# A change to a kernel

A Trainium2 kernel in raw Bass. Each change is traced through the code before it is run; then its result is given, and at the end why.

## The inputs

From the reference program:

~~~python
D_MODEL = 1024
BATCH = 1
SEQ = 256
DEPTH = 1
HEAD_DIM = 128
HEADS_PER_GROUP = 4
ATTN_GROUPS = ((128, 1), (512, 4), (2048, 16))
N_ATTN_GROUPS = len(ATTN_GROUPS)
ATTN_HEADS = HEADS_PER_GROUP * N_ATTN_GROUPS
ATTN_QK_WIDTH = ATTN_HEADS * HEAD_DIM
ATTN_OUT_WIDTH = HEADS_PER_GROUP * HEAD_DIM
BLOCK = 128
ROPE_THETA = 500000.0
ROPE_DIM = HEAD_DIM // 4
SSM_WIDTH = 512
SSM_GROUP = 16
SSM_GROUPS = SSM_WIDTH // SSM_GROUP
SSM_STATE = 64
DT_MIN = 0.001
DT_MAX = 0.1
D_FF = -(-8 * D_MODEL // (3 * 256)) * 256
PLE_DIM = 256
EPS = 1e-6
IN_WIDTH = 3 * ATTN_QK_WIDTH + SSM_WIDTH + 2 * D_MODEL
DEPTH_2 = 2
GRID_W = 64
CTX_LEN = 256
N_MIXERS = 4
Q_BLOCK = 128
ROPE_THETA_2 = 10000.0
NORM_EPS = 1e-6
CONV_WIDTH = 31
CONV_PAD = CONV_WIDTH // 2
GQA_HEADS = 16
GQA_KV_HEADS = 4
GQA_GROUP = GQA_HEADS // GQA_KV_HEADS
GQA_HEAD_DIM = D_MODEL // GQA_HEADS
POOL_WINDOWS = (2, 4, 8, 16)
POOL_GROUP = D_MODEL // len(POOL_WINDOWS)
MLA_HEADS = 16
MLA_NOPE = 64
MLA_V = 64
def setup_inputs(seed=0):
    out = dict(first_inputs(seed))
    for name, value in second_inputs(seed + 1).items():
        if name != "x":
            out[name + "_2"] = value
    return out
def setup_inputs(seed=0):
    import zlib
    import numpy as np
    out = dict(_drawn_inputs(seed))
    spreads = {}
    factors = {'g_mix': 3.822,
     'a_re': 8.0,
     'a_im': 3.353,
     'log_dt': 3.443,
     'b_re': 4.783,
     'b_im': 4.719,
     'c_re': 4.659,
     'c_im': 4.687,
     'ctx_2': 4.027,
     'norm1_g_2': 5.177,
     'conv_b_dw_2': 8.0,
     'conv_ln_g_2': 5.015,
     'conv_ln_b_2': 8.0,
     'gqa_q_norm_2': 8.0,
     'gqa_k_norm_2': 8.0}
    for name, (base, spread) in spreads.items():
        noise = np.random.default_rng([zlib.crc32(name.encode()), seed]).standard_normal(out[name].shape)
        drawn = base * np.exp(spread * noise) if base else spread * noise
        out[name] = __import__('jax').numpy.asarray(drawn.astype(out[name].dtype))
    for name, factor in factors.items():
        out[name] = (out[name] * factor).astype(out[name].dtype)
    return out
~~~

## The kernel

This version passes the check below. Parts that the changes do not touch are left out, as marked.

~~~python
from contextlib import ExitStack
import numpy as np
import concourse.bass as bass
from concourse import mybir
ALU = mybir.AluOpType
ACT = mybir.ActivationFunctionType
F32 = mybir.dt.float32
F32R = mybir.dt.float32r
I32 = mybir.dt.int32
AX_X = mybir.AxisListType.X
P = 128
TR = 8
D = 1024
KD = D // P
T1 = 256
HD = 128
NHG = 4
# ... lines 18 to 52 left out
def each_block(eng, phase, body, roll=True):
    b0, n = FIRST[phase], COUNT[phase]
    l = 0
    while l < n:
        if roll and l >= 4 and (b0 + l) % 4 == 0 and n - l >= 8:
            quads = (n - l - 1) // 4
            with eng.Fori(0, quads) as i:
                for k in range(4):
                    body(Pos(b0 + l + k, l + k, i))
            l += 4 * quads
# ... lines 63 to 74 stand in the diff
CW = sum(w for _, w in CONSTS)
def program(nc, I, out):
    ctx = ExitStack()
    with ctx:
        def sb(name, shape, dt=F32):
# ... lines 80 to 85 left out
        ahi = sb("ahi", [P, 4096], F32R)
        alo = sb("alo", [P, 4096], F32R)
        X = sb("X", [P, 2, KD, T1])
        cst = sb("cst", [P, CW])
        C = {}
        at = 0
        for name, w in CONSTS:
            C[name] = cst[:, at:at + w]
            at += w
        rope = sb("rope", [P, 2, T1])
        rstd = sb("rstd", [P, 512])
        sp = sb("sp", [P, 24, 16])
        mods = sb("mods", [P, 2, MODS, 2])
        amul = sb("amul", [P, 8, 2])
        scc = sb("scc", [P, 46])
        stat = sb("stat", [P, 64])
        modrow = rstd[:, :].rearrange("p (r w) -> p r w", r=2)
        A = sb("A", [P, 22016])
        def area(start, n):
            return A[:, start:start + n]
        o = 0
        q_s = area(o, 3072).rearrange("p (h t) -> p h t", h=12); o += 3072
        k_s = area(o, 3072).rearrange("p (h t) -> p h t", h=12); o += 3072
        v_s = area(o, 3072).rearrange("p (a w) -> p a w", a=2); o += 3072
        u_s = area(o, 1024).rearrange("p (c t) -> p c t", c=4); o += 1024
        GATES = o
# ... lines 112 to 130 left out
        assert o <= 22016, o
# ... lines 132 to 142 left out
        hid1 = area(0, DFF // P * T1)
# ... lines 144 to 149 left out
        UPW = T1 + 30
        upad = area(0, 16 * UPW).rearrange("p (c s t) -> p c s t", c=KD, s=2)
        cacc = area(16 * UPW, 4096).rearrange("p (c s t) -> p c s t", c=KD, s=2)
        SB2 = 16 * UPW + 4096
        wdw = area(SB2, KD * 31).rearrange("p (c j) -> p c j", c=KD)
        sgc = area(SB2 + 248, 1024).rearrange("p (r w) -> p r w", r=2)
        ctp = area(SB2 + 248 + 1024, 1024).rearrange("p (r w) -> p r w", r=2)
        mean_s = area(SB2 + 2296, 512)
        csq = area(SB2 + 2808, 2048).rearrange("p (r w) -> p r w", r=4)
        diag = area(14336, 1024).rearrange("p (r w) -> p r w", r=8)
        assert SB2 + 2808 + 2048 <= 14336
        modraw1 = area(15872, 6144).rearrange("p (r w) -> p r w", r=6)
        qg = area(0, 2048).rearrange("p (c t) -> p c t", c=8)
        kg = area(2048, 1024).rearrange("p (c t) -> p c t", c=2)
        vg = area(3072, 1024).rearrange("p (a w) -> p a w", a=4)
        gtab = area(17408, 512).rearrange("p (s t) -> p s t", s=2)
        gt1 = area(4608, 1024).rearrange("p (r w) -> p r w", r=2)
        gt2 = area(5632, 1024).rearrange("p (r w) -> p r w", r=2)
        gsq = area(6656, 3072)
        pg = area(9728, 2048).rearrange("p (r a w) -> p r a w", r=2, a=2)
        ptg = area(11776, 2048).rearrange("p (r w) -> p r w", r=2)
        pb = [ctx.enter_context(nc.psum_tensor(f"bank{n}", [P, 512], F32)) for n in range(8)]
# ... lines 172 to 179 left out
        modrow_ready = sem("modrow_ready")
# ... lines 181 to 200 left out
        dch = sem("dve_chain")
# ... lines 202 to 250 left out
        cp_used = sem("conv_product_used")
        conv_pool = sem("conv_pool")
        conv_dve = sem("conv_dve")
# ... lines 254 to 261 left out
        lstd_ready = sem("ln_std_ready")
# ... lines 263 to 277 left out
        def cols(w, lo, n, kn=KD):
# ... lines 279 to 315 left out
        def _(sync):
            def load(phase, p):
                if p.b is not None and (p.least >= 4 or FIRST[phase] >= 4):
                    sync.wait_ge(wlo_ready, p.b - 3)
                src = source(phase, p)
                dst = raw[:, p.k, :].rearrange("p (c m) -> p c m", c=src.shape[1])
                sync.dma_start(dst, src).then_inc(landed[p.k], 16)
            def load_mod(layer, t):
                ring_, landed_ = (modraw1, modraw1_landed) if layer else (modraw, modraw_landed)
                n = len(landed_)
                if t >= n:
                    sync.wait_ge(modraw_used, layer * HALVES + t - n + 1)
# ... lines 328 to 374 left out
        SUM_BANK = [7, 7, 0, 0, 7, 7, 7]
# ... lines 376 to 390 left out
        def sums(pe, r):
            for u in range(NU[r]):
                pe.wait_ge(sq_ready, NBASE[r] + u + 1)
                s = flat(SQ_AT[r], u)
                if NU[r] == 4:
                    pe.matmul(pb[SUM_BANK[r]][:, 0:256], C["ones"], s[:, 0:256], start=(u == 0), stop=False)
                    mm = pe.matmul(pb[SUM_BANK[r]][:, 0:256], C["ones"], s[:, 256:512], start=False, stop=(u == 3))
                else:
                    mm = pe.matmul(pb[SUM_BANK[r]][:, :], C["ones"], s, start=(u == 0), stop=(u == 7))
                mm.then_inc(sq_used, 1)
        def std(act, r):
            w = 256 if NU[r] == 4 else 512
            act.wait_ge(sq_used, NBASE[r + 1])
            act.activation(rstd[:, 0:w], pb[SUM_BANK[r]][:, 0:w], ACT.Sqrt, scale=1.0 / D, bias=epsb).then_inc(std_ready, 1)
        def hi_parts(act, r):
            for u in range(NU[r]):
                act.wait_ge(n_ready, NBASE[r] + u + 1)
                act.activation(ahi[:, 512 * u:512 * u + 512], flat(NB_AT[r], u), ACT.Copy).then_inc(nhi_ready, 1)
        def lo_parts(pool, r):
            for u in range(NU[r]):
                pool.wait_ge(nhi_ready, NBASE[r] - 4 * (r > 2) + u + 1)
                pool.tensor_tensor(alo[:, 512 * u:512 * u + 512], flat(NB_AT[r], u),
                                   ahi[:, 512 * u:512 * u + 512].bitcast(F32), ALU.subtract).then_inc(nlo_ready, 1)
        def wait_norm(pe, r, kc=None):
            n = NU[r] if kc is None else (kc // 2 + 1 if NU[r] == 4 else kc + 1)
# ... lines 416 to 420 left out
        ROT_BANK = [0, 1, 0, 5, 4, 7]
# ... lines 422 to 424 left out
        def _(act):
# ... lines 426 to 430 left out
            def hi(p_b, q, k):
# ... lines 432 to 434 left out
                act.activation(whi[:, k % 2, :], raw[:, kk, :], ACT.Copy).then_inc(whi_ready, 1)
# ... lines 436 to 441 left out
            for b in range(2):
# ... lines 443 to 446 left out
                act.activation(whi[:, b, :], raw[:, b, :], ACT.Copy).then_inc(whi_ready, 1)
# ... lines 448 to 450 left out
            act.activation(scc[:, 0:16], C["cc"], ACT.Sigmoid).then_inc(scc_ready, 1)
# ... lines 452 to 466 left out
            def attention_exp(n):
# ... lines 468 to 471 left out
                act.activation(pr[:, n % 2, 0:w], sm[:, 0:w], ACT.Exp, bias=stat[:, n:n + 1],
                               accum_out=stat[:, 8 + n:9 + n]).then_inc(exp_done, 1)
            def attention_pt(n):
# ... lines 475 to 477 left out
                for kt in range(1 + n % 2):
                    c = act.activation(pt[:, 384 * kt:384 * kt + 384], pb[2 + kt][:, 0:384], ACT.Copy)
                c.then_inc(pt_ready, 1)
            def attention_out(n):
                c0 = 2048 + 256 * (n // 2) + 128 * (n % 2)
                act.wait_ge(o_done, n + 1)
                act.activation(ahi[:, c0:c0 + 128], pb[6][:, 0:128], ACT.Copy).then_inc(ohi_ready, 1)
# ... lines 485 to 495 left out
            def yhi(c):
                act.wait_ge(gelu_ready, c + 1)
                act.activation(ahi[:, 3072 + 256 * c:3328 + 256 * c], u_s[:, c, :], ACT.Copy).then_inc(yhi_ready, 1)
            def mod_rows(layer, m):
                n = 6 * layer + m
                act.wait_ge(modraw_used, HALVES * layer + KD * (m + 1))
                if m >= 2:
                    act.wait_ge(mod_turned, n - 1)
                bank = pb[2 + m % 2] if layer else pb[7]
                act.activation(modrow[:, m % 2, :], bank[:, 0:256], ACT.Copy).then_inc(modrow_ready, 1)
            for l in range(28):
                p = Pos(l, l)
                if l % 4 == 2 and l > 2:
                    mod_rows(0, (l - 6) // 4)
                attention_early(l - GATE0)
                ahead(p)
                bank = pb[l % 2][:, :].rearrange("p (a t) -> p a t", a=2)
                act.wait_ge(block_done, p.b + 1)
                if l < Q0:
                    act.activation(u_s[:, 2 * l:2 * l + 2, :], bank, ACT.Copy).then_inc(evac["in"], 1)
                    if l == 1:
                        rotary_sines()
                elif l < K0:
                    act.activation(q_s[:, 2 * (l - Q0):2 * (l - Q0) + 2, :], bank, ACT.Copy).then_inc(evac["in"], 1)
                elif l < V0:
                    act.activation(k_s[:, 2 * (l - K0):2 * (l - K0) + 2, :], bank, ACT.Copy).then_inc(evac["in"], 1)
                elif l < GATE0:
                    if l == V0:
                        act.wait_ge(ct_ready, 1)
                    act.activation(v_s[:, :, 256 * (l - V0):256 * (l - V0) + 256], bank, ACT.Copy)\
                       .then_inc(evac["in"], 1)
                else:
                    if l == GATE0:
                        act.wait_ge(y_done, NTILE)
                    act.activation(gates[:, 2 * (l - GATE0):2 * (l - GATE0) + 2, :], bank, ACT.Tanh, scale=0.5)\
# ... lines 531 to 553 left out
            for j in range(2):
                act.wait_ge(mix_ready, j + 1)
                for s in range(2):
                    act.activation(ahi[:, 1024 * j + 512 * s:1024 * j + 512 * s + 512],
                                   mix[:, 1024 * j + 512 * s:1024 * j + 512 * s + 512], ACT.Copy)\
# ... lines 559 to 573 left out
            def hidden_hi(l, base, total, w, h, at, l_static):
# ... lines 575 to 579 left out
                act.activation(ahi[:, at + w * s:at + w * s + w], h[:, bass.ds(w * (l + 2), w)], ACT.Copy)\
# ... lines 581 to 595 left out
            act.activation(ahi[:, 3584:4096], pin, ACT.Copy).then_inc(phi_ready, 1)
            for u in range(4):
                act.wait_ge(evac["down"], u + 1)
                act.activation(ahi[:, 512 * u:512 * u + 512].rearrange("p (a t) -> p a t", a=2),
                               X[:, 0, 2 * u:2 * u + 2, :], ACT.Copy).then_inc(xhi_ready, 1)
            last_ahead("down")
            ph[0] = "ple"
            for l in range(5):
# ... lines 604 to 606 left out
                if l == 0:
                    for s in range(4):
                        c = act.activation(plep[:, 512 * s:512 * s + 512], pb[s][:, :], ACT.Copy)
# ... lines 610 to 612 left out
            squares(act, 2, lambda u: [(evac["ple"], u + 1)])
            std(act, 2)
            last_ahead("ple")
            squares(act, 3, lambda u: [(n_ready, NBASE[3]), (ctx_landed, 16)])
            std(act, 3)
# ... lines 618 to 624 stand in the diff
                act.activation(diag[:, i % 8, :], C["ident"], ACT.Copy,
                               scale=wdw[:, CONV_PE[i // TAPS], i % TAPS:i % TAPS + 1]).then_inc(diag_ready, 1)
            def convolved(n):
                c = CONV_PE[n]
                act.wait_ge(tap_done, TAPS * (n + 1))
# ... lines 630 to 650 stand in the diff
                if p.least % 2:
                    act.wait_ge(block_done, p.b + 1)
                    for m in range(2):
                        n = p.l - 1 + m
                        if n >= 2:
# ... lines 656 to 660 left out
            for i in range(len(CONV_PE) * TAPS):
# ... lines 662 to 669 left out
            for u in range(KD):
# ... lines 671 to 673 left out
                act.activation(csq[:, u % 4, :], cacc[:, u, :, :].rearrange("p s t -> p (s t)"), ACT.Square)\
                   .then_inc(vsq_ready, 1)
            act.wait_ge(vsum_done, KD)
            act.activation(rstd[:, :], pb[6][:, :], ACT.Sqrt, scale=1.0 / D, bias=epsb).then_inc(lstd_ready, 1)
            for u in range(KD):
                act.wait_ge(lnx_ready, u + 1)
                act.activation(csq[:, u % 4, :], cacc[:, u, :, :].rearrange("p s t -> p (s t)"), ACT.Sigmoid)\
                   .then_inc(lns_ready, 1)
                if u >= 1:
                    v = u - 1
                    act.wait_ge(lny_ready, v + 1)
                    act.activation(ahi[:, 512 * v:512 * v + 512], cacc[:, v, :, :].rearrange("p s t -> p (s t)"),
                                   ACT.Copy).then_inc(lnhi_ready, 1)
            act.wait_ge(lny_ready, KD)
            act.activation(ahi[:, 512 * 7:4096], cacc[:, 7, :, :].rearrange("p s t -> p (s t)"),
                           ACT.Copy).then_inc(lnhi_ready, 1)
# ... lines 690 to 693 left out
            def relus(p):
# ... lines 695 to 697 left out
                for m in range(1 if one else 2):
                    if one:
                        n, w = p.l, 32 + p.l
                        par, src = (p.least % 2), pb[p.k]
                        first = p.least < 2
                    else:
                        n, w = p.l * 2 + m, p.l * 2 + m
                        par, src = m, pb[2 * p.k + m]
# ... lines 706 to 708 left out
                    act.activation(rl[:, par, :], src[:, :], ACT.Relu).then_inc(relu_ready, 1)
# ... lines 710 to 736 left out
            def head_std(e):
                n = UNITS[e]
                act.wait_ge(gq_ms, e + 1)
                act.activation(gsq[:, 512 * n:512 * n + 512], pb[MS_BANK[e]][:, :], ACT.Sqrt, scale=1.0 / 64,
                               bias=epsb).then_inc(gq_std, 1)
            ph[0] = "qkv"
            for l in range(7):
# ... lines 744 to 749 left out
                if l == 0:
                    for m in range(2):
                        c = act.activation(kg[:, m, :], pb[m][:, :], ACT.Copy)
                elif l == 1:
# ... lines 754 to 764 left out
            def gexp(h):
                for qt in range(2):
# ... lines 767 to 769 left out
                    act.activation(pg[:, h % 2, qt, :], pb[2 * (h % 2) + qt][:, :], ACT.Exp,
                                   bias=stat[:, 16 + 2 * (h % 2) + qt:17 + 2 * (h % 2) + qt], scale=0.125,
# ... lines 772 to 802 left out
        def _(dve):
# ... lines 804 to 871 left out
            dve.tensor_tensor(scc[:, 0:16], scc[:, 0:16], C["cc"], ALU.mult).then_inc(silu_ready, 1)
# ... lines 873 to 934 left out
            def rotate(n):
                t = q_s if n < 6 else k_s
                m = n % 6
                part = t[0:32, 2 * m:2 * m + 2, :]
# ... lines 939 to 945 left out
                dve.tensor_tensor(part, part, rotb, ALU.add).then_inc(roped, 1)
# ... lines 947 to 979 left out
            def store_mods(layer):
                dve.wait_ge(mod_turned, 6 * layer + 6)
# ... lines 982 to 1030 left out
            for j in range(4):
                dve.wait_ge(mixhi_ready, j + 1)
                dve.tensor_tensor(alo[:, 512 * j:512 * j + 512], mix[:, 512 * j:512 * j + 512],
                                  ahi[:, 512 * j:512 * j + 512].bitcast(F32), ALU.subtract).then_inc(mixlo_ready, 1)
# ... lines 1035 to 1047 left out
            def add_to_x(name, p, bank):
                dve.wait_ge(block_done, p.b + 1)
                xu = X[:, 0, 2 * p.l:2 * p.l + 2, :]
                dve.tensor_tensor(xu, xu, bank[:, :].rearrange("p (a t) -> p a t", a=2), ALU.add)\
# ... lines 1052 to 1054 left out
            norm_gain(1, C["gffn"], None)
# ... lines 1056 to 1077 left out
            for u in range(4):
                dve.wait_ge(xhi_ready, u + 1)
                dve.tensor_tensor(alo[:, 512 * u:512 * u + 512].rearrange("p (a t) -> p a t", a=2),
                                  X[:, 0, 2 * u:2 * u + 2, :],
                                  ahi[:, 512 * u:512 * u + 512].bitcast(F32).rearrange("p (a t) -> p a t", a=2),
# ... lines 1083 to 1096 left out
            norm_gain(2, C["gfinal"], None)
            def modulate_amul(layer, s, g):
                sc = mods[:, layer, 8 * s:8 * s + 8, :]
                gb = g.unsqueeze(2).broadcast_to([P, 8, 2])
                link(dve.scalar_tensor_tensor(amul[:, :, :], sc, 1.0, gb, ALU.add, ALU.mult))
            def norm_mod(r, layer, shift, g):
                modulate_amul(layer, shift + 1, g)
                reciprocal_std(r)
                rs = rstd[:, :].rearrange("p (s t) -> p s t", s=2)
                nb0 = NBASE[r] - 4 * (r > 2)
                for u in range(NU[r]):
# ... lines 1108 to 1110 left out
                    if NU[r] == 8:
                        link(dve.tensor_tensor(nb, X[:, :, u, :], rs, ALU.mult))
                        for s in range(2):
                            i = dve.tensor_scalar(nb[:, s, :], nb[:, s, :], amul[:, u, s:s + 1],
                                                  mods[:, layer, 8 * shift + u, s:s + 1], ALU.mult, ALU.add)
                    else:
                        link(dve.tensor_tensor(nb, X[:, 0, 2 * u:2 * u + 2, :],
                                               rstd[:, 0:256].unsqueeze(1).broadcast_to([P, 2, T1]), ALU.mult))
                        for a in range(2):
                            c = 2 * u + a
                            i = dve.tensor_scalar(nb[:, a, :], nb[:, a, :], amul[:, c, 0:1],
                                                  mods[:, layer, 8 * shift + c, 0:1], ALU.mult, ALU.add)
                    i.then_inc(n_ready, 1)
# ... lines 1124 to 1135 stand in the diff
                        dve.wait_ge(u_ready, c + 1)
                        link(dve.tensor_scalar(acc, src, wdw[:, c, 0:1], C["convb"][:, c:c + 1], ALU.mult, ALU.add))
                    elif j < 30:
                        link(dve.scalar_tensor_tensor(acc, src, wdw[:, c, j:j + 1], acc, ALU.mult, ALU.add))
                    else:
                        dve.scalar_tensor_tensor(acc, src, wdw[:, c, j:j + 1], acc, ALU.mult, ALU.add)\
                           .then_inc(conv_dve, 1)
            def dve_pw1(p):
                if p.least % 2:
                    for m in range(2):
                        c = p.l - 1 + m
                        dve.wait_ge(sig_ready, 15 + c + 1)
                        dve.tensor_tensor(upad[:, c, :, 15:15 + T1],
# ... lines 1149 to 1157 left out
            for u in range(KD):
                cu = cacc[:, u, :, :].rearrange("p s t -> p (s t)")
                dve.tensor_tensor(cu, cu, mean_s, ALU.subtract).then_inc(cen_ready, 1)
            dve.wait_ge(lstd_ready, 1)
            link(dve.reciprocal(rstd[:, :], rstd[:, :]))
            for u in range(KD):
                cu = cacc[:, u, :, :].rearrange("p s t -> p (s t)")
                link(dve.tensor_tensor(cu, cu, rstd[:, :], ALU.mult))
                dve.tensor_scalar(cu, cu, C["lng"][:, u:u + 1], C["lnb"][:, u:u + 1], ALU.mult, ALU.add)\
                   .then_inc(lnx_ready, 1)
                if u >= 1:
                    v = u - 1
                    cv = cacc[:, v, :, :].rearrange("p s t -> p (s t)")
                    dve.wait_ge(lns_ready, v + 1)
                    dve.tensor_tensor(cv, cv, csq[:, v % 4, :], ALU.mult).then_inc(lny_ready, 1)
            cv = cacc[:, 7, :, :].rearrange("p s t -> p (s t)")
            dve.wait_ge(lns_ready, 8)
            dve.tensor_tensor(cv, cv, csq[:, 3, :], ALU.mult).then_inc(lny_ready, 1)
            def gated_add(layer, gate, c, s, src):
                xs = X[:, s, c, :]
                return dve.scalar_tensor_tensor(xs, src, mods[:, layer, 8 * gate + c, s:s + 1], xs,
# ... lines 1179 to 1190 left out
            norm_mod(4, 0, 3, C["g2"][:, 0:8])
# ... lines 1192 to 1203 left out
            norm_mod(5, 1, 0, C["g1"][:, 8:16])
            last_ahead("ff2a")
            ph[0] = "qkv"
            def head_norm(e):
# ... lines 1208 to 1211 left out
                g = C["qn"] if n < 4 else C["kn"]
                dve.scalar_tensor_tensor(x, x, g, rs, ALU.mult, ALU.mult).then_inc(gq_n, 1)
            def head_rotate(e):
                n = UNITS[e]
                x = area(512 * n, 512)
                if n < 4:
                    part = x.rearrange("p (a t) -> p a t", a=2)
                    rot = pb[ROT_BANK[e]][:, :].rearrange("p (a t) -> p a t", a=2)
                    cb, sbb = (gtab[:, s, :].unsqueeze(1).broadcast_to([P, 2, T1]) for s in range(2))
                    a, b = (t[:, n % 2, :].rearrange("p (a t) -> p a t", a=2) for t in (gt1, gt2))
                else:
                    part, rot = x[:, 0:256], pb[ROT_BANK[e]][:, 0:256]
# ... lines 1224 to 1229 left out
                link(dve.tensor_tensor(a, part, cb, ALU.mult))
                dve.tensor_tensor(part, a, b, ALU.add).then_inc(gq_ready, 1)
# ... lines 1232 to 1254 left out
            def glo(h):
# ... lines 1256 to 1258 left out
                dve.tensor_tensor(alo[l0:l0 + 64, c0:c0 + 256], pb[6 + h % 2][l0:l0 + 64, 0:256],
                                  ahi[l0:l0 + 64, c0:c0 + 256].bitcast(F32), ALU.subtract).then_inc(olo_ready, 1)
# ... lines 1261 to 1277 left out
            norm_mod(6, 1, 3, C["g2"][:, 8:16])
# ... lines 1279 to 1288 left out
        def _(pool):
# ... lines 1290 to 1308 left out
            def tables(g, part):
                if g >= 2 and part == 0:
                    pool.wait_ge(g_ready, 2 * g - 2)
                for n in (range(6), range(6, 8))[part]:
# ... lines 1313 to 1327 left out
            def turn_forward(j):
                s, jj = j // 2 % 2, j % 2
                cb, sbb = (tab[:, s, k, jj, :].unsqueeze(1).broadcast_to([P, 2, T1]) for k in range(2))
# ... lines 1331 to 1345 left out
            for c in range(4):
                pool.wait_ge(yhi_ready, c + 1)
                pool.tensor_tensor(alo[:, 3072 + 256 * c:3328 + 256 * c], u_s[:, c, :],
                                   ahi[:, 3072 + 256 * c:3328 + 256 * c].bitcast(F32), ALU.subtract)\
# ... lines 1350 to 1355 left out
            def hidden_lo(n, count, w, h, at):
                for l in range(count):
                    s = l % 4
                    pool.wait_ge(hhi_ready, n + l + 1)
                    pool.tensor_tensor(alo[:, at + w * s:at + w * s + w], h[:, w * l:w * l + w],
                                       ahi[:, at + w * s:at + w * s + w].bitcast(F32), ALU.subtract)\
                        .then_inc(hlo_ready, 1)
            hidden_lo(0, 11, 512, hid1, 2048)
            pool.wait_ge(phi_ready, 1)
            pool.tensor_tensor(alo[:, 3584:4096], pin, ahi[:, 3584:4096].bitcast(F32), ALU.subtract)\
                .then_inc(plo_ready, 1)
            pool.wait_ge(evac["ple"], 4)
# ... lines 1368 to 1382 stand in the diff
                pool.tensor_tensor(alo[:, 512 * u:512 * u + 512], cacc[:, u, :, :].rearrange("p s t -> p (s t)"),
                                   ahi[:, 512 * u:512 * u + 512].bitcast(F32), ALU.subtract).then_inc(lnlo_ready, 1)
            lo_parts(pool, 4)
            def squares_of(n, count):
                with pool.Fori(0, count // 2) as i:
# ... lines 1388 to 1398 left out
        def _(pe):
            def three(out_, w_hi, w_lo, a_hi, a_lo, start, stop, **kw):
                pe.matmul(out_, w_hi, a_hi, start=start, stop=False, **kw)
                pe.matmul(out_, w_hi, a_lo, start=False, stop=False, **kw)
                return pe.matmul(out_, w_lo, a_hi, start=False, stop=stop, **kw)
            def tiles(p, kn):
                w = BLK // kn
                return (t[:, p.k % 2, :].rearrange("p (c m) -> p c m", c=kn) for t in (whi, wlo)), w
# ... lines 1407 to 1419 stand in the diff
                (wh, wl), _ = tiles(p, KD)
                for a in range(na):
                    for c in range(KD):
                        x0 = t * c + P * a
                        bank = pb[(p.l % 2 if na == 2 else 2 + a // 2)]
                        mm = three(bank[:, 256 * (a % 2):256 * (a % 2) + 256], ahi[:, x0:x0 + P], alo[:, x0:x0 + P],
                                   wh[:, c, :], wl[:, c, :], c == 0, c == KD - 1)
                mm.then_inc(block_done, 1)
            def row_block(p, at, t, last, bank0=0):
                pe.wait_ge(wlo_ready, p.b + 1)
                (wh, wl), _ = tiles(p, 2)
                s = at + 2 * t * (p.least % 4)
                per = 512 // t
                for c, m in ([(c, m) for m in range(8) for c in range(2)] if last else
                             [(c, m) for c in range(2) for m in range(8)]):
                    o_ = pb[bank0 + m // per][:, t * (m % per):t * (m % per) + t]
                    mm = three(o_, wh[:, c, P * m:P * m + P], wl[:, c, P * m:P * m + P],
                               ahi[:, s + t * c:s + t * c + t], alo[:, s + t * c:s + t * c + t],
                               p.least == 0 and c == 0 and m % per == 0, last and c == 1,
                               skip_group_check=True)
                    if last and c == 1 and m % per == per - 1 and m < 7:
                        mm.then_inc(bank_done, 1)
                mm.then_inc(block_done, 1)
            def half(bank, m):
                return pb[bank][:, 256 * m:256 * m + 256]
            def mod_piece(layer, t):
                m, c = divmod(t, KD)
                bank = pb[2 + m % 2] if layer else pb[7]
                ring_, landed_ = (modraw1, modraw1_landed) if layer else (modraw, modraw_landed)
                r, k = divmod(t, len(landed_))
                if c == 0 and m >= 1 + layer:
                    pe.wait_ge(modrow_ready, 6 * layer + m - layer)
                pe.wait_ge(landed_[k], 16 * (r + 1))
                for n in range(4):
                    mm = pe.matmul(bank[32 * n:32 * n + 32, 0:256], scc[:, 2 * c:2 * c + 32],
                                   ring_[:, k, 256 * n:256 * n + 256], start=(c == 0), stop=(c == KD - 1))
                mm.then_inc(modraw_used, 1)
            def mod_turn(layer, m):
                pe.wait_ge(modrow_ready, 6 * layer + m + 1)
                pick = C["ident"].rearrange("p (g w) -> p g w", g=4)[:, :, 0:2]
                for n in range(2):
                    x0 = 256 + 16 * m + 8 * n
                    mm = pe.matmul(pb[7][:, x0:x0 + 8], modrow[:, m % 2, P * n:P * n + P], pick,
                                   start=True, stop=True)
                mm.then_inc(mod_turned, 1)
            pe.wait_ge(cst_landed, 16)
            sums(pe, 0)
            def ssm_bu(j):
                r = 32 * (j % 4)
                if j == 0:
                    pe.wait_ge(ssm_landed, 32)
# ... lines 1471 to 1473 left out
                for s in range(2):
                    mm = pe.matmul(half(2 + 2 * (j % 2), s), bl[r:r + 32, j // 4, s, :], u_s[r:r + 32, j // 4, :],
                                   start=True, stop=True)
                mm.then_inc(bu_done, 1)
            def ssm_y(j):
# ... lines 1479 to 1484 left out
                for s in range(2):
                    mm = pe.matmul(pb[6][r:r + 32, 256 * (c % 2):256 * (c % 2) + 256], ct[:, s, j, :],
                                   h_s[:, j % 2, s, :], start=(s == 0), stop=(s == 1))
                mm.then_inc(y_done, 1)
            def rotation(n):
# ... lines 1490 to 1493 left out
                pe.matmul(pb[3][0:32, :], C["rotg"][0:32, 0:32], t[0:32, 2 * m:2 * m + 2, :],
                          start=True, stop=True).then_inc(rot_done, 1)
            def scores(n):
# ... lines 1497 to 1501 left out
                for kt in range(1 + qt):
                    for g in range(NG):
                        mm = pe.matmul(pb[4 + kt][:, P * g:P * g + P], q_s[:, NHG * g + h, P * qt:P * qt + P],
                                       k_s[:, NHG * g + h, P * kt:P * kt + P], start=True, stop=True)
                mm.then_inc(s_done, 1)
            def turn_probs(n):
# ... lines 1508 to 1510 left out
                for kt in range(1 + n % 2):
                    for g in range(NG):
                        x0 = 384 * kt + P * g
                        mm = pe.transpose(pb[2 + kt][:, P * g:P * g + P], pr[:, n % 2, x0:x0 + P], C["ident"])
                mm.then_inc(pt_done, 1)
            def weigh(n):
# ... lines 1517 to 1523 left out
                for kt in range(1 + qt):
                    for g in range(NG):
                        mm = pe.matmul(pb[6][:, 0:128], v_s[:, kt, P * (NHG * g + h):P * (NHG * g + h) + P],
                                       pt[:, 384 * kt + P * g:384 * kt + P * g + P],
                                       start=(kt == 0 and g == 0), stop=(kt == qt and g == NG - 1))
                mm.then_inc(o_done, 1)
# ... lines 1530 to 1536 left out
            for l in range(28):
# ... lines 1538 to 1540 left out
                if V0 <= l < GATE0:
                    token_block(p, T1, 2)
                else:
                    feature_block(p, KD, lambda m: half(l % 2, m), 0, T1,
# ... lines 1545 to 1564 left out
            for l in range(2):
                feature_block(Pos(FIRST["attnproj"] + l, l), 4, lambda m: half(2 * l + m // 2, m % 2), 2048, T1)
            pe.wait_ge(ylo_ready, 4)
            pe.wait_ge(mod_ready, 1)
            for l in range(4):
                if l == 2:
                    pe.wait_ge(evac["glu"], 2)
                feature_block(Pos(FIRST["glu"] + l, l), 4, lambda m: half(4 + 2 * (l % 2) + m // 2, m % 2), 3072, T1)
            pe.wait_ge(evac["attnproj"], 2)
            for l in range(4):
                feature_block(Pos(FIRST["out"] + l, l), KD, lambda m: half(l, m), 0, T1,
                              (lambda c: pe.wait_ge(mixlo_ready, c // 2 + 1)) if l == 0 else None)
            sums(pe, 1)
            def pe_ffn(p):
                if p.least >= 4:
                    pe.wait_ge(evac["ffn"], 2 * p.h - 2)
                feature_block(p, KD, lambda m: half(p.k, m), 0, T1,
                              (lambda c: wait_norm(pe, 1, c)) if p.least == 0 else None)
            each_block(pe, "ffn", pe_ffn)
            for l in range(11):
                pe.wait_ge(hlo_ready, l + 1)
                row_block(Pos(FIRST["down"] + l, l), 2048, T1, l == 10, 4)
            pe.wait_ge(plo_ready, 1)
            for l in range(5):
                p = Pos(FIRST["ple"] + l, l)
                if l == 0:
                    feature_block(p, 2, lambda m: half(m // 2, m % 2), 3584, T1)
                else:
                    feature_block(p, KD, lambda m: half(3 + l, m), 0, T1,
# ... lines 1594 to 1605 left out
            def mod_pieces(most):
                while pieces and most > 0:
                    t = pieces.pop(0)
                    most -= 1
                    mod_piece(1, t)
                    if t % KD == 5 and KD < t < 5 * KD:
                        mod_turn(1, t // KD - 1)
            mod_pieces(PRE)
            pe.wait_ge(u_ready, KD)
            for i in range(len(CONV_PE) * TAPS):
                n, j = divmod(i, TAPS)
                pe.wait_ge(diag_ready, i + 1)
                pe.matmul(pb[n][:, :], diag[:, i % 8, :], upad[:, CONV_PE[n], :, j:j + T1],
                          start=(j == 0), stop=(j == TAPS - 1)).then_inc(tap_done, 1)
                if i % EV == EV - 1:
# ... lines 1621 to 1631 stand in the diff
            for u in range(KD):
# ... lines 1633 to 1639 stand in the diff
                if l == 1:
                    mod_turn(1, 4)
                    mod_turn(1, 5)
                if l == 3:
                    pe.wait_ge(mod_ready, 2)
                feature_block(p, KD, lambda m: pb[2 * p.k + m][:, :], 0, 512,
# ... lines 1646 to 1648 left out
            def pe_ff1(p, one, r):
                if p.least >= 4:
                    pe.wait_ge(relu_ready, 32 + p.l - 3 if one else 2 * p.l - 6)
                feature_block(p, KD, (lambda m: half(p.k, m)) if one else (lambda m: pb[2 * p.k + m][:, :]), 0,
                              T1 if one else 512, (lambda c: wait_norm(pe, r, c)) if p.least == 0 else None)
            each_block(pe, "ff1a", lambda p: pe_ff1(p, False, 4))
            pe.wait_ge(relu_ready, 32)
            def pe_ff2(p, name, n, at, t):
                pe.wait_ge(hlo_ready, n + 1 + p.l)
                row_block(p, at, t, p.least == COUNT[name] - 1)
# ... lines 1659 to 1661 left out
            def head_sums(e):
# ... lines 1663 to 1666 left out
                pe.matmul(pb[MS_BANK[e]][:, :], C["halves"], gsq[:, 512 * n:512 * n + 512], start=True, stop=True)\
                  .then_inc(gq_ms, 1)
            def head_turn(e):
# ... lines 1670 to 1674 left out
                pe.matmul(pb[ROT_BANK[e]][:, 0:w], C["rotg"], area(512 * n, w), start=True, stop=True)\
                  .then_inc(gq_rot, 1)
            for l in range(7):
# ... lines 1678 to 1680 left out
                elif l == 0:
                    feature_block(p, KD, lambda m: pb[m][:, :], 0, 512, lambda c: wait_norm(pe, 5, c))
                elif l == 1:
                    token_block(p, 512, 4)
                else:
                    pe.wait_ge(wlo_ready, p.b + 1)
                    (wh, wl), _ = tiles(p, KD)
                    for m in range(2):
                        for c in range(KD):
                            mm = three(half(2 + l, m), wh[:, c, P * m:P * m + P], wl[:, c, P * m:P * m + P],
                                       ahi[:, 512 * c:512 * c + 256], alo[:, 512 * c:512 * c + 256],
                                       c == 0, c == KD - 1)
                    mm.then_inc(block_done, 1)
# ... lines 1694 to 1699 left out
            def gscores(h):
# ... lines 1701 to 1712 left out
                for qt in range(2):
                    mm = pe.matmul(pb[2 * (h % 2) + qt][:, :], qg[l0:l0 + 64, c, P * qt:P * qt + P],
                                   kg[l0:l0 + 64, kh // 2, :], start=True, stop=True)
                mm.then_inc(s_done, 1)
            def gturn(h):
# ... lines 1718 to 1720 left out
                for qt in range(2):
                    for kt in range(4):
                        x0 = 256 * (kt % 2) + P * qt
                        mm = pe.transpose(pb[4 + kt // 2][:, x0:x0 + P], pg[:, h % 2, qt, P * kt:P * kt + P],
                                          C["ident"])
                mm.then_inc(pt_done, 1)
            def gweigh(h):
# ... lines 1728 to 1732 left out
                for kt in range(4):
                    mm = pe.matmul(pb[6 + h % 2][l0:l0 + 64, 0:256], vg[:, kt, 64 * kh:64 * kh + 64],
                                   ptg[:, h % 2, 256 * kt:256 * kt + 256], start=(kt == 0), stop=(kt == 3))
                mm.then_inc(o_done, 1)
# ... lines 1737 to 1780 left out
def kernel(**a):
# ... lines 1782 to 1791 left out
    parts.update(
        gmix=chunked(a["g_mix"][0]), gffn=chunked(a["g_ffn"][0]), gfinal=chunked(a["g_final"]),
        convb=chunked(a["conv_b_dw_2"][0]), lng=chunked(a["conv_ln_g_2"][0]), lnb=chunked(a["conv_ln_b_2"][0]),
# ... lines 1795 to 1806 left out
    for part, (b, c) in enumerate(((a["b_re"], a["c_re"]), (a["b_im"], a["c_im"]))):
# ... lines 1808 to 1837 left out
~~~

## The check

Each version is built for the chip and then run in the instruction-level simulator with its race detector on. The run must end, and the outputs must be finite and agree with the reference within bounds. A version can fail by a data race, a semaphore race, a deadlock, NaN or inf, wrong values, a read of memory that it has not written, or a refusal by the build. The simulator fills memory that was never written with NaN and refuses most reads of bytes that still belong to an earlier tile. The race detector takes semaphore waits and drains, with what follows from them, as order. Queue order serves between TensorE's matmuls and transposes, except in the row-tile case below; on another engine it does not order a compute instruction's write after an earlier compute instruction's read, whatever the distance. It also counts as data races, when nothing orders them, two engines on one PSUM bank and 32-partition quadrant, reads included; two matmuls from different row tiles of one tiling mode into one bank and quadrant; and two Pool instructions in which different Q7 cores both read or both write the same 16 partitions, the cores being counted from each operand's start partition. A wait on an engine's compute instruction covers its earlier compute instructions. Most reads of SBUF or PSUM bytes last written under another tensor's name are refused, padding included.

## Change 1, to the kernel above

~~~diff
--- before.py
+++ after.py
@@ -63,12 +63,12 @@
         else:
             body(Pos(b0 + l, l))
             l += 1
-CONV_DVE = [0, 2, 4, 5, 6]
-CONV_POOL = [1, 3]
+CONV_DVE = [(0, 0, 2), (2, 0, 2), (4, 0, 2), (5, 0, 2), (6, 0, 1)]
+CONV_POOL = [(1, 0, 2), (3, 0, 2), (6, 1, 1)]
 CONV_PE = [7]
 TAPS = 31
-PRE, EV, LNP = 12, 4, 21
-CONV_ORDER = [0, 2, 1, 4, 3, 5, 7, 6]
+PRE, EV, LNP = 12, 4, 13
+CONV_ORDER = [0, 2, 1, 4, 3, 7, 5, 6]
 CONSTS = [("ident", 128), ("ones", 128), ("halves", 128), ("rotg", 128), ("invf", 1),
           ("gmix", 8), ("gffn", 8), ("gfinal", 8), ("convb", 8), ("lng", 8), ("lnb", 8), ("g1", 16), ("g2", 16),
           ("bmod", 96), ("qn", 1), ("kn", 1), ("dskip", 4), ("lr", 16), ("li", 16), ("ldt", 16), ("cc", 16)]
@@ -618,7 +618,7 @@
             act.dma_start(wdw, I["w_dw"]).then_inc(dw_landed, 16)
             hi_parts(act, 3)
             ph[0] = "pw1"
-            taps = [(c, j) for c in CONV_POOL for j in range(31)]
+            taps = [(i, j) for i in range(len(CONV_POOL)) for j in range(TAPS)]
             def diagonal(i):
                 if i >= 8:
                     act.wait_ge(tap_done, i - 7)
@@ -630,21 +630,22 @@
                 act.activation(cacc[:, c, :, :], pb[n][:, :].rearrange("p (s t) -> p s t", s=2), ACT.Identity,
                                bias=C["convb"][:, c:c + 1]).then_inc(conv_out, 1)
             def products(p, most):
-                while taps and most > 0 and (p is None or taps[0][0] // 2 * 2 + 1 < p.l):
-                    c, j = taps.pop(0)
+                while taps and most > 0 and (p is None or CONV_POOL[taps[0][0]][0] // 2 * 2 + 1 < p.l):
+                    i, j = taps.pop(0)
+                    c, s, ns = CONV_POOL[i]
                     most -= 1
-                    src = upad[:, c, :, j:j + T1]
+                    src = upad[:, c, s:s + ns, j:j + T1]
                     if j == 0:
                         act.wait_ge(dw_landed, 16)
                         act.wait_ge(pad_ready, 1)
                         act.wait_ge(u_ready, c + 1)
-                        act.activation(cacc[:, c, :, :], src, ACT.Identity, bias=C["convb"][:, c:c + 1],
+                        act.activation(cacc[:, c, s:s + ns, :], src, ACT.Identity, bias=C["convb"][:, c:c + 1],
                                        scale=wdw[:, c, 0:1]).then_inc(conv_init, 1)
                         continue
-                    n = 30 * CONV_POOL.index(c) + j - 1
+                    n = (TAPS - 1) * i + j - 1
                     if n >= 2:
                         act.wait_ge(cp_used, n - 1)
-                    act.activation(ctp[:, n % 2, :].rearrange("p (s t) -> p s t", s=2), src, ACT.Copy,
+                    act.activation(ctp[:, n % 2, 0:T1 * ns].rearrange("p (s t) -> p s t", s=ns), src, ACT.Copy,
                                    scale=wdw[:, c, j:j + 1]).then_inc(cp_ready, 1)
             def act_pw1(p):
                 ahead(p)
@@ -1124,12 +1125,13 @@
             last_ahead("ple")
             norm_mod(3, 0, 0, C["g1"][:, 0:8])
             ph[0] = "pw1"
-            taps = [(c, j) for c in CONV_DVE for j in range(31)]
+            taps = [(i, j) for i in range(len(CONV_DVE)) for j in range(TAPS)]
             def convolve(p, most):
-                while taps and most > 0 and (p is None or taps[0][0] // 2 * 2 + 1 <= p.l):
-                    c, j = taps.pop(0)
+                while taps and most > 0 and (p is None or CONV_DVE[taps[0][0]][0] // 2 * 2 + 1 <= p.l):
+                    i, j = taps.pop(0)
+                    c, s, ns = CONV_DVE[i]
                     most -= 1
-                    src, acc = upad[:, c, :, j:j + T1], cacc[:, c, :, :]
+                    src, acc = upad[:, c, s:s + ns, j:j + T1], cacc[:, c, s:s + ns, :]
                     if j == 0:
                         dve.wait_ge(dw_landed, 16)
                         dve.wait_ge(pad_ready, 1)
@@ -1368,15 +1370,16 @@
             pool.memset(upad[:, :, :, 0:15], 0.0)
             pool.memset(upad[:, :, :, 15 + T1:UPW], 0.0).then_inc(pad_ready, 1)
             lo_parts(pool, 3)
-            for i, c in enumerate(CONV_POOL):
-                acc = cacc[:, c, :, :]
+            for i, (c, s, ns) in enumerate(CONV_POOL):
+                acc = cacc[:, c, s:s + ns, :]
                 pool.wait_ge(conv_init, i + 1)
                 for j in range(1, 31):
                     n = 30 * i + j - 1
                     pool.wait_ge(cp_ready, n + 1)
                     if j > 1:
                         pool.wait_ge(cp_used, n)
-                    pool.tensor_tensor(acc, acc, ctp[:, n % 2, :].rearrange("p (s t) -> p s t", s=2), ALU.add)\
+                    pool.tensor_tensor(acc, acc, ctp[:, n % 2, 0:T1 * ns].rearrange("p (s t) -> p s t", s=ns),
+                                       ALU.add)\
                         .then_inc(cp_used, 1)
             for u in range(KD):
                 pool.wait_ge(lnhi_ready, u + 1)
@@ -1407,13 +1410,14 @@
             def feature_block(p, kn, outs, at, t, chunk_wait=None):
                 pe.wait_ge(wlo_ready, p.b + 1)
                 (wh, wl), w = tiles(p, kn)
-                for m in range(w // P):
-                    for c in range(kn):
-                        if chunk_wait and m == 0:
-                            chunk_wait(c)
-                        mm = three(outs(m), wh[:, c, P * m:P * m + P], wl[:, c, P * m:P * m + P],
-                                   ahi[:, at + t * c:at + t * c + t], alo[:, at + t * c:at + t * c + t],
-                                   c == 0, c == kn - 1)
+                ms = range(w // P)
+                for c, m in ([(c, m) for c in range(kn) for m in ms] if chunk_wait and t == 512 else
+                             [(c, m) for m in ms for c in range(kn)]):
+                    if chunk_wait and m == 0:
+                        chunk_wait(c)
+                    mm = three(outs(m), wh[:, c, P * m:P * m + P], wl[:, c, P * m:P * m + P],
+                               ahi[:, at + t * c:at + t * c + t], alo[:, at + t * c:at + t * c + t],
+                               c == 0, c == kn - 1)
                 mm.then_inc(block_done, 1)
             def token_block(p, t, na):
                 pe.wait_ge(wlo_ready, p.b + 1)
@@ -1621,11 +1625,13 @@
                     mod_pieces(1)
             mod_pieces(LNP)
             for i, c in enumerate(CONV_ORDER):
-                if c in CONV_DVE:
-                    pe.wait_ge(conv_dve, CONV_DVE.index(c) + 1)
-                elif c in CONV_POOL:
-                    pe.wait_ge(cp_used, 30 * (CONV_POOL.index(c) + 1))
-                else:
+                for n, part in enumerate(CONV_DVE):
+                    if part[0] == c:
+                        pe.wait_ge(conv_dve, n + 1)
+                for n, part in enumerate(CONV_POOL):
+                    if part[0] == c:
+                        pe.wait_ge(cp_used, (TAPS - 1) * (n + 1))
+                if c in CONV_PE:
                     pe.wait_ge(conv_out, CONV_PE.index(c) + 1)
                 mm = pe.matmul(pb[6][:, :], C["ones"], cacc[:, c, :, :], start=(i == 0), stop=(i == KD - 1))
             mm.then_inc(msum_done, 1)
@@ -1633,7 +1639,6 @@
                 pe.wait_ge(vsq_ready, u + 1)
                 pe.matmul(pb[6][:, :], C["ones"], csq[:, u % 4, :], start=(u == 0), stop=(u == KD - 1))\
                   .then_inc(vsum_done, 1)
-                mod_pieces(1)
             mod_pieces(HALVES)
             for l in range(4):
                 p = Pos(FIRST["pw2"] + l, l)
~~~

### Trace

1. Hunks in order.
- Constants: channel 6 splits into (6,0,1) on VectorE and (6,1,1) on Pool; `LNP` 21 to 13; `CONV_ORDER` puts 7 before 5.
- ACT `taps`/`products`: indexed by part; touches `cacc`, `ctp`, `conv_init`, `cp_ready`.
- VectorE `convolve`: indexed by part; touches `cacc`, `conv_dve`.
- Pool loop: three parts; `ctp` reads of width `T1 * ns`; `cp_used`.
- `feature_block`: chunk outermost when `chunk_wait and t == 512`.
- PE sums: waits per part; bank 6.
- `mod_pieces(1)` leaves the variance loop; banks 2, 3, 7, `modraw_used`, `modrow_ready`.

2. Do the parts cover every channel once? VectorE holds 0, 2, 4, 5 in full and 6 with s=0. Pool holds 1, 3 in full and 6 with s=1. PE holds 7. That is 8 channels by 2 halves with no overlap. `CONV_ORDER` lists 0,2,1,4,3,7,5,6, each once; `start` falls on i=0 and `stop` on i=7.

3. VectorE counts. There are 5 parts of 31 taps. Part 4, j=0 initialises `cacc[:, 6, 0:1, :]` from `upad[:, 6, 0:1, 0:256]` after `u_ready` 7. j=1..29 are linked, and j=30 increments `conv_dve`, so values run 1 to 5. `c`, `s`, `ns` are set before `src, acc`, and `wait_ge(u_ready, c + 1)` still sees the channel.

4. ACT products. The first tap of part 0 has c=1, j=0: `conv_init` becomes 1. j=1 gives n=0. Part 1 starts its products at n=30. Part 2 has c=6, s=1, ns=1: j=0 writes `cacc[:, 6, 1:2, :]` with `convb` column 6 and brings `conv_init` to 3. j=1 gives n=60, which waits `cp_used >= 59`; that covers add n=58, the last reader of slot 0. j=30 gives n=89, waiting 88, which covers add 87 on slot 1. The slot rule holds across the part boundary.

5. Shapes for part 2. The ACT output is `ctp[:, n % 2, 0:256]` viewed with s=1, so [P,1,256], and the source slice is [P,1,256]. Pool reads the same 256 words that ACT has just written, and none beyond. All operands are SBUF, legal for both engines.

6. Pool order. For i=2, `conv_init >= 3` orders the seed. j=1: n=60, waits `cp_ready >= 61`. j=2: n=61, waits `cp_used >= 61`, so add n=60 has landed before `acc` is read again. The last is n=89 with `cp_used` reaching 90. Output and inputs start at partition 0, so each core keeps its own partitions.

7. Could ACT seed `cacc[:, 6, 1]` while something still uses those bytes? The seed waits `u_ready` 7. That increment follows VectorE's product of the pw1 blocks, which follows the matmuls that waited for norm 3's high and low parts. Readers of those bytes from before norm 3 are therefore finished. Channels 1 and 3 are seeded through the same chain.

8. Does ACT reach part 2 at all? The phase-time gate asks `7 < p.l`, false for 8 blocks of pw1, so these taps depend on the calls with `p is None`. The calls themselves are left out (lines 662 to 669). Taps rise from 62 to 93; a call with a small cap would leave PE short of `cp_used` 90. The printed lines neither show nor exclude it.

9. PE waits before the mean. Channel 0: `conv_dve` 1. Channel 2: 2. Channel 1: `cp_used` 30. Channel 4: 3. Channel 3: 60. Channel 7: `conv_out` 1. Channel 5: 4. Channel 6: the first loop waits 5, the second waits 90. Both halves have landed before the matmul reads [P,2,256]. VectorE's later `cu - mean_s` over channel 6 reads Pool's half; the mean comes from bank 6, whose `msum_done` follows the 90 wait. Its own wait is in a left-out line, but the mean requires it.

10. `feature_block`, new order. With w=256, `ms` is 0, 1: (0,0),(0,1),(1,0)...(7,1). `chunk_wait(c)` runs at m=0, before m=1 of the same chunk. At 512 columns each m needs a full bank, as in `pb[2 * p.k + m]` and qkv's `pb[m]`. Two open groups lie in different banks, and the Trainium skill's PSUM page limits the clearing by a group's first matmul to its own bank and quadrants. The groups do not disturb each other. Matmuls complete in program order, so the single `block_done` on (7,1) covers both.

11. Bank m=1 is now written after only chunk 0's wait. Is an old reader still there? For ff1a and qkv, chunk 0 follows a norm whose standard deviation sums all eight chunks of updated X, so earlier banks have been evacuated. For pw1, sum bank 0 was read by `std` before VectorE's reciprocal and hence before chunk 0. For pw2, banks 0 and 1 were released before the layer norm; `conv_out` covers bank 0. The T1=256 cases keep the old order.

12. Mod pieces. Before the mean: 12 + 31//4 = 7, + 13 = 32, where it was 40. Within them, t=16 needs row 0, t=24 needs row 1; turns 0, 1 and 2 come at t=13, 21, 29, and turn 2 needs row 2, filled after 24 pieces. ACT's row 3 waits `modraw_used` 48+32 = 80, exactly what PE has then issued, and `mod_turned` 8, given by turn 1.

13. Would anything need piece 33 before the variance? Row 4 waits 48+40 = 88. If ACT took row 4 ahead of its squares, PE would wait on `vsq_ready` and ACT on 88. The placement is left out. Turn 3 at t=37 and pieces 32 to 47 now come after the variance loop; t=40 needs row 3, available from 80. Rows 4 and 5 are turned at pw2 l=1, ahead of writing banks 2 and 3, so they can be taken late.

14. Sync side: `load_mod` for t waits 48+t-5, so with 32 pieces used it can issue up to t=37. A pw2 weight load queued behind t=38 would be held until after the variance. Its queue position is not printed. After the loop `mod_pieces(HALVES)` empties the list before any pw2 block.

15. Weighing. No printed line gives a race, bad count or wrong sum. The remaining danger is a hang through unseen placement of ACT's rows, the mod loads or a tap cap. The total of 32 meets row 3's threshold exactly, which is consistent with rows 0 to 3 before the squares. The riskiest new access is the PE read of `cacc[:, 6]` written by three engines, closed by `pe.wait_ge(cp_used, (TAPS - 1) * (n + 1))` beside the `conv_dve` wait. The forecast is a pass.

Verdict before the run: it passes the check (chance of passing: 82 in 100).

### Result

The version failed with a data race.

~~~text
RaceCondition: Single-core race (core 0)
READ(rstd) without proper synchronization with prior op WRITE(rstd) which is DVE instruction #655, but this READ is only synchronized with DVE instructions through #654.
Prior Instruction I-3728 : DVE Reciprocal wait:S[ln_std_ready]>=1 out=[dt.float32@rstd_set:[[512, 128], [1, 512]]] in=[dt.float32@rstd_set:[[512, 128], [1, 512]]]  update:S[dve_chain]++1
Current Instruction I-10260 :  PE Matmult wait:S[modrow_ready]>=10 out=[dt.float32@bank7_set+304:[[512, 128], [1, 8]]] in=[dt.float32@cst_set:[[759, 128], [32, 4], [1, 2]], dt.float32@rstd_set+256:[[512, 128], [1, 128]]] start_tensor_calc=True stop_tensor_calc=True tile_size=(128, 128) tile_position=(0, 0) 
~~~

## Trying a fix

The matmul waiting `modrow_ready` >= 10 is `mod_turn(1, 3)`: it reads `modrow[:, 1, :]`, an alias of `rstd[:, 256:512]`, and writes bank 7 from column 304. The write it races with is VectorE's `reciprocal` of `rstd` after `ln_std_ready`. Formerly 12 + 7 + 21 = 40 pieces preceded the mean, so `t` = 37 turned row 3 there. `LNP` 13 ends at piece 31, and without pieces in the variance loop turn 3 follows it, while ACT's `Sqrt` and the reciprocal overwrite the row. Row 3 itself is early: the former turn blocked PE before the mean that `Sqrt` needs. Turn 3 must precede the variance sums. Its row needs only 32 pieces, so moving the turn alone keeps `LNP` and the deferred pieces. Turns 0 to 2 stay early; rows 4 and 5 turn in pw2.

~~~diff
--- before.py
+++ after.py
@@ -1613,5 +1613,5 @@
                     most -= 1
                     mod_piece(1, t)
-                    if t % KD == 5 and KD < t < 5 * KD:
+                    if t % KD == 5 and KD < t < 4 * KD:
                         mod_turn(1, t // KD - 1)
             mod_pieces(PRE)
@@ -1625,4 +1625,5 @@
                     mod_pieces(1)
             mod_pieces(LNP)
+            mod_turn(1, 3)
             for i, c in enumerate(CONV_ORDER):
                 for n, part in enumerate(CONV_DVE):
~~~

Turn 3 now reads `rstd` before the last `vsum_done`, which `Sqrt` awaits, so ACT and VectorE overwrite the row only afterwards. Row 3's thresholds, 80 pieces and `mod_turned` 8, are met before PE waits, and turns remain in order with the same total of 12. The new wait stands near the old one. What remains is a later fault hidden by this one, likely around rows 4 and 5 or the mod loads, whose placing is not printed. Chance of passing: 86 in 100.

The patched version passed the check.

The pass bears out that turn 3 came too late and that its early place is met without deadlock; it does not time anything, and the patched version was not run on a chip. The patch cures the fault, keeping `LNP` 13 and the deferred pieces. PE again waits for row 3 before the mean. The try is too strict in saying that turn 3 must precede the variance sums: it need only precede the last of them, because `Sqrt` waits for `vsum_done` of `KD`. The ACT line that fills row 3 is left out; that it stands before `Sqrt` is inferred from the first kernel, which passed with turn 3 ahead of the mean. `LNP` 19 would also bring `t` = 37 ahead, undoing part of the change.

## Why change 1 failed

The rule is the message's: a read must be synchronized with the prior write to the same bytes, under whichever name. Before the change PE's own order protected the row: the turn preceded the sums whose `vsum_done` the Sqrt awaits. A chip is exposed too, since the Trainium skill's overview calls unsynced access to the same memory a real hazard. The turn can read standard deviations or their reciprocals instead of modulation values.

The trace in hindsight. Step 13 had the event in hand: "Turn 3 at t=37 and pieces 32 to 47 now come after the variance loop". It tested this only for piece availability and deadlock, and never asked whether row 3's bytes stay intact until the later turn.

Step 1 listed banks and semaphores for that hunk but not `modrow`, which `mod_turn` reads. Two printed lines settle it: `modrow = rstd[:, :].rearrange("p (r w) -> p r w", r=2)`, and `act.activation(rstd[:, :], pb[6][:, :], ACT.Sqrt, ...)` after `act.wait_ge(vsum_done, KD)`.

Step 12's count of 32 pieces and the threshold of 80 are right, but a met threshold says nothing about the row's lifetime. Step 15's "No printed line gives a race" is therefore false, and its riskiest access, the PE read of `cacc[:, 6]`, was the wrong place. The danger that it kept, a hang, was not the one that remained.

To carry over. When a change moves a read later on one engine's queue, look up the buffer's aliases and check that every write meant to come after that read, under any name, is still ordered after it, not only that the data is ready.
